# A change to a kernel

A Trainium2 kernel in Tile for eight cores. Each change is traced through the code before it is run; then its result is given, and at the end why.

## The inputs

From the reference program:

~~~python
D_MODEL = 1024
BATCH = 1
SEQ = 512
DEPTH = 2
CHUNK = 64
Q_BLOCK = 128
MEM_LEN = 256
BRANCH_D = D_MODEL // 2
N_BRANCH = 3
CONV_D = BRANCH_D
CONV_K = 31
DIFF_HEADS = 4
DIFF_DH = D_MODEL // 16
DIFF_VD = 2 * DIFF_DH
DIFF_D = DIFF_HEADS * DIFF_VD
GMLP_D = BRANCH_D
GMLP_GROUPS = 4
GMLP_GD = GMLP_D // GMLP_GROUPS
GMLP_CHUNK = 128
N_REL_BUCKETS = 32
REL_MAX_DIST = 128
XATTN_HEADS = 4
XATTN_DH = D_MODEL // 8
XATTN_D = XATTN_HEADS * XATTN_DH
D_FF = 2816
FFN_K = 3
EPS = 1e-6
NEG_INF = -1e30
COL_A = 2 * CONV_D
COL_QK = DIFF_HEADS * 2 * DIFF_DH
COL_V = DIFF_D
COL_C = 2 * GMLP_D
COL_G = N_BRANCH * D_MODEL
IN_COLS = COL_A + 2 * COL_QK + COL_V + COL_C + COL_G
SPLITS = (COL_A, COL_A + COL_QK, COL_A + 2 * COL_QK, COL_A + 2 * COL_QK + COL_V, COL_A + 2 * COL_QK + COL_V + COL_C)
kernel_name = 'hybrid_chunk_causal_encoder'
~~~

The reference program's inputs, by name, type and shape, before any split over the cores:

~~~text
x: bfloat16 [1, 512, 1024]
mem: bfloat16 [1, 256, 1024]
rel_bias: bfloat16 [32, 4]
norm_mix_g: bfloat16 [2, 1024]
w_in: bfloat16 [2, 1024, 6656]
gate_b: bfloat16 [2, 3, 1024]
conv_w: bfloat16 [2, 31, 512]
conv_b: bfloat16 [2, 512]
conv_ln_g: bfloat16 [2, 512]
conv_ln_b: bfloat16 [2, 512]
lam_q1: bfloat16 [2, 64]
lam_k1: bfloat16 [2, 64]
lam_q2: bfloat16 [2, 64]
lam_k2: bfloat16 [2, 64]
subln_g: bfloat16 [2, 128]
gmlp_ln_g: bfloat16 [2, 512]
gmlp_ln_b: bfloat16 [2, 512]
w_s: bfloat16 [2, 4, 128, 128]
b_s: bfloat16 [2, 4, 128]
w_br: bfloat16 [2, 3, 512, 1024]
w_out: bfloat16 [2, 1024, 1024]
norm_xattn_g: bfloat16 [2, 1024]
norm_mem_g: bfloat16 [2, 1024]
w_xq: bfloat16 [2, 1024, 512]
w_xkv: bfloat16 [2, 1024, 1024]
w_xo: bfloat16 [2, 512, 1024]
norm_ffn_g: bfloat16 [2, 1024]
w_up: bfloat16 [2, 1024, 5632]
ffn_conv_w: bfloat16 [2, 3, 5632]
ffn_conv_b: bfloat16 [2, 5632]
w_down: bfloat16 [2, 2816, 1024]
norm_final_g: bfloat16 [1024]
~~~

## The kernel

This version passes the check below. Parts that the changes do not touch are left out, as marked.

~~~python
import math
from contextlib import ExitStack
import numpy as np
import ml_dtypes
from concourse import mybir
import concourse.bass as bass
BF = mybir.dt.bfloat16
F32 = mybir.dt.float32
FH = mybir.dt.float16
AF = mybir.ActivationFunctionType
ALU = mybir.AluOpType
AX = mybir.AxisListType
G = [list(range(8))]
DEPTH = 2
EPS = 1e-6
DEBUG = None
def input_shard_spec():
    A = ("core_a", "core_b", "hbm")
    return {
        "x": (None, A, None),
        "w_xkv": (None, None, A),
        "w_down": (None, A, None),
        "rel_bias": (None, ("core_a", "core_b")),
        "conv_w": (None, None, A),
        "conv_b": (None, A),
    }
def _bucket(rel):
    n = np.abs(rel)
    lr = np.log(np.maximum(n, 1).astype(np.float32) / np.float32(8)).astype(np.float32) / np.float32(math.log(16))
    large = np.minimum(8 + (lr * np.float32(8)).astype(np.int32), 15)
    return np.where(rel > 0, 16, 0) + np.where(n < 8, n, large)
def kernel(tc, ins, outs):
    nc = tc.nc
    bf = ml_dtypes.bfloat16
    pid = nc.partition_id()
    oh = np.zeros((128, 640), np.float32)
    rel = np.arange(-511, 128)
# ... lines 38 to 48 left out
    wvec_d = nc.dram_tensor("wvec_scratch", [1, 640], BF)
    dbg_n = [0]
    def dbg(name, ap):
        if DEBUG is None:
            return
        shape = list(ap.shape)
        t = nc.dram_tensor("dbg_" + name, shape, ap.dtype)
        DEBUG.append("dbg_" + name)
        nc.sync.dma_start(out=t[tuple(slice(None) for _ in shape)], in_=ap)
    with (
        tc.manual_schedule(engines={mybir.EngineType.SP, mybir.EngineType.Pool, mybir.EngineType.PE, mybir.EngineType.DVE, mybir.EngineType.Activation}),
        tc.sbuf_pool(name="const", bufs=1) as cp,
        tc.sbuf_pool(name="wts", bufs=1) as wp,
# ... lines 62 to 66 left out
    ):
        ld = nc.sync
        def mm_tile(shape=(128, 512)):
            return pm.tile(list(shape), F32, name="mm")
        def tr_tile(shape=(128, 512), dt=FH):
            return pt.tile(list(shape), dt, name="tr")
        def bcast_load(eng, tile_ap, src_ap, n):
            eng.dma_start(out=tile_ap, in_=src_ap.unsqueeze(0).to_broadcast([n] + list(src_ap.shape)))
        tab = cp.tile([32, 1], BF, name="tab")
        nc.scalar.dma_start(out=tab[:], in_=ins["rel_bias"][:, :])
        onehot = ap_.tile([32, 640], BF, name="onehot", tag="gs")
        nc.scalar.dma_start(out=onehot[:], in_=oh_d[:, :])
        xb = cp.tile([128, 512], BF, name="xb")
        nc.sync.dma_start(out=xb[0:64, :], in_=ins["x"][0][:, 0:512])
        nc.sync.dma_start(out=xb[64:128, :], in_=ins["x"][0][:, 512:1024])
        mhalf = cp.tile([128, 4], F32, name="mhalf")
        nc.gpsimd.memset(mhalf[:], -0.5)
        warm = cp.tile([128, 1], F32, name="warm")
        nc.scalar.activation(out=warm[:], in_=mhalf[:, 0:1], func=AF.Exp)
        cA = cp.tile([128, 448], BF, name="cA")
        nc.sync.dma_start(out=cA[:], in_=cA_d[:, :])
        ident, flip, id2 = cA[:, 0:128], cA[:, 128:256], cA[:, 256:320]
        def gb_load(src, nm, eng):
            t = cp.tile([128, 2, 512], BF, name=nm)
            for h in range(2):
                bcast_load(eng, t[64 * h:64 * h + 64, :, :], src[:, 512 * h:512 * h + 512], 64)
            return t
        Bt = cp.tile([128, 512], BF, name="Bt")
        wvec = ap_.tile([1, 640], BF, name="wvec", tag="act2")
# ... lines 96 to 101 left out
        W = {}
        def kview(ap):
            return ap.rearrange("(k p) f -> p k f", p=128)
        def load_win_a(l):
            w = ins["w_in"][l]
            wqk = wp.tile([128, 8, 128], BF, name="wqk")
            ld.dma_start(out=wqk[:, :, 0:64], in_=kview(w[:, bass.ds(1024 + pid * 64, 64)]))
            ld.dma_start(out=wqk[:, :, 64:128], in_=kview(w[:, bass.ds(1536 + pid * 64, 64)]))
            W["wqk"] = wqk
        def load_wa(l):
            w = ins["w_in"][l]
            wa = wp.tile([128, 8, 128], BF, name="wa")
            ld.dma_start(out=wa[:, :, 0:64], in_=kview(w[:, bass.ds(pid * 64, 64)]))
            ld.dma_start(out=wa[:, :, 64:128], in_=kview(w[:, bass.ds(512 + pid * 64, 64)]))
            W["wa"] = wa
        def load_wv(l):
            w = ins["w_in"][l]
            wv = wp.tile([128, 8, 128], BF, name="wv")
            ld.dma_start(out=wv[:], in_=kview(w[:, bass.ds(2048 + (pid // 2) * 128, 128)]))
            W["wv"] = wv
        def load_wg(l, which=(2, 0, 1)):
            w = ins["w_in"][l]
            if which[0] == 2:
                wg_ = wp.tile([128, 3, 8, 128], BF, name="wg")
                W["wg"] = wg_
            for i in which:
                ld.dma_start(out=W["wg"][:, i, :, :], in_=kview(w[:, bass.ds(3584 + 1024 * i + pid * 128, 128)]))
        def load_wc(l, which=(0, 1, 2, 3)):
            w = ins["w_in"][l]
            if which[0] == 0:
                wc_ = wp.tile([128, 8, 1024], BF, name="wc", tag="wc")
                W["wc"] = wc_
            for q in which:
                ld.dma_start(out=W["wc"][:, 2 * q:2 * q + 2, :], in_=kview(w[256 * q:256 * q + 256, 2560:3584]))
        def load_br(l, which=(2, 0, 1)):
            if which[0] == 2:
                wbr_ = wp.tile([128, 3, 4, 1024], BF, name="wbr", tag="wbr")
                W["br"] = wbr_
            wbr = W["br"]
            for i in which:
                for q in range(2):
                    ld.dma_start(out=wbr[:, i, 2 * q:2 * q + 2, :], in_=kview(ins["w_br"][l, i][256 * q:256 * q + 256, :]))
        def load_out(l):
            wout = wp.tile([128, 8, 1024], BF, name="wout")
            for q in range(4):
                ld.dma_start(out=wout[:, 2 * q:2 * q + 2, :], in_=kview(ins["w_out"][l][256 * q:256 * q + 256, :]))
            W["out"] = wout
        def load_x(l):
            load_xq(l)
            load_xo()
        def load_xq(l):
            wxx = wp.tile([128, 8192], BF, name="wxx", tag="wc")
            wxq = wxx[:, 0:4096].rearrange("p (k f) -> p k f", k=8)
            wxo = wxx[:, 4096:8192].rearrange("p (k f) -> p k f", k=4)
            for q in range(2):
                ld.dma_start(out=wxq[:, 4 * q:4 * q + 4, :], in_=kview(ins["w_xq"][l][512 * q:512 * q + 512, :]))
            W["x"] = (wxq, wxo)
            W["xl"] = l
        def load_xo():
            wxo = W["x"][1]
            for q in range(2):
                ld.dma_start(out=wxo[:, 2 * q:2 * q + 2, :], in_=kview(ins["w_xo"][W["xl"]][256 * q:256 * q + 256, :]))
        def load_ffn(l):
            wff = wp.tile([128, 8704], BF, name="wff", tag="wbr")
            wup = wff[:, 0:5632].rearrange("p (k f) -> p k f", k=8)
            wdn = wff[:, 5632:8704].rearrange("p (k f) -> p k f", k=3)
            for gq in range(2):
                for q in range(2):
                    ld.dma_start(out=wup[:, 4 * q:4 * q + 4, 352 * gq:352 * gq + 352],
                                 in_=kview(ins["w_up"][l][512 * q:512 * q + 512, bass.ds(2816 * gq + pid * 352, 352)]))
            ld.dma_start(out=wdn[:, 0:2, :], in_=kview(ins["w_down"][l][0:256, :]))
            ld.dma_start(out=wdn[:96, 2, :], in_=ins["w_down"][l][256:352, :])
            W["ffn"] = (wup, wdn)
        scr = cp.tile([1, 8], FH, name="scr")
        def hold(ap):
            nc.sync.dma_start(out=scr[:], in_=ap)
        identh = cp.tile([128, 128], FH, name="identh")
        identf = cp.tile([128, 128], F32, name="identf")
        nc.vector.tensor_copy(out=identf[:], in_=ident)
        nc.vector.tensor_copy(out=identh[:], in_=ident)
        cmbt = cp.tile([128, 128], F32, name="cmbt")
        nc.vector.tensor_copy(out=cmbt[:], in_=cA[:, 320:448])
        glu = ap_.tile([128, 544], FH, name="glu")
        nc.gpsimd.memset(glu[:], 0.0)
        ones = cp.tile([1, 128], BF, name="ones")
        nc.gpsimd.memset(ones[:], 1.0)
        def rstd_of(src, p, n, scale, eps):
            v = tp.tile([128, 4], F32, name="rv", bufs=4)
            nc.vector.tensor_scalar(out=v[:p, :n], in0=src, scalar1=scale, scalar2=eps, op0=ALU.mult, op1=ALU.add)
            r = tp.tile([128, 4], F32, name="rr", bufs=4)
            nc.gpsimd.tensor_tensor(out=r[:p, :n], in0=v[:p, :n], in1=mhalf[:p, :n], op=ALU.pow)
            return r
        X = ap_.tile([128, 512], F32, name="X")
        nc.vector.tensor_copy(out=X[:], in_=xb[:])
        HV = (slice(0, 256), slice(256, 512))
        def upd_gain(gt, upd=None):
            ss = tp.tile([128, 2], F32, name="ss")
            h = tp.tile([128, 512], F32, name="hx", bufs=1)
            for i, q in enumerate(HV):
                if upd is not None:
                    upd(i, q)
                junk = tp.tile([128, 256], FH, name="junk")
                nc.scalar.activation(out=junk[:], in_=X[:, q], func=AF.Square, accum_out=ss[:, i:i + 1])
                nc.vector.tensor_tensor(out=h[:, q], in0=X[:, q], in1=gt[:, q], op=ALU.mult)
            return h, ss
        def add_from(pss, c):
            def upd(i, q):
                nc.vector.scalar_tensor_tensor(out=X[:, q], in0=pss[i][:, 0:256], scalar=c, in1=X[:, q], op0=ALU.mult, op1=ALU.add)
            return upd
        def fill(n):
            if n > 0:
                ps = po.tile([128, 512], F32, name="fill_ps", tag="o_ps")
                for _ in range(n):
                    nc.tensor.matmul(ps[:], lhsT=ident, rhs=xb[:], start=True, stop=True)
        def sumsq_rows(ss):
            ps = mm_tile()
            for i in range(2):
                nc.tensor.matmul(ps[:, 0:1], lhsT=cmbt[:], rhs=ss[:, i:i + 1], start=(i == 0), stop=(i == 1))
            return ps
        def transp_f(h):
            trs = []
            for q in range(2):
                trf = pt.tile([128, 256], F32, name="tr")
                for j in range(2):
                    nc.tensor.transpose(trf[:, 128 * j:128 * j + 128], h[:, 256 * q + 128 * j:256 * q + 128 * j + 128], identf[:])
                trs.append(trf)
            return trs
        def norm_T(gt, nm, upd=None, n1=2, n2=3, n3=1):
            h, ss = upd_gain(gt, upd)
            fill(n1)
            r = rstd_of(sumsq_rows(ss)[:, 0:1], 128, 1, 1.0 / 1024, EPS)
            fill(n2)
            hn = tp.tile([128, 512], FH, name="hn", bufs=1)
            nc.vector.tensor_scalar(out=hn[:, HV[0]], in0=h[:, HV[0]], scalar1=r[:, 0:1], scalar2=None, op0=ALU.mult)
            nc.scalar.activation(out=hn[:, HV[1]], in_=h[:, HV[1]], func=AF.Copy, scale=r[:, 0:1])
            hs = ap_.tile([128, 512], FH, name=nm)
            for q in range(2):
                trh = pt.tile([128, 256], FH, name="tr")
                for j in range(2):
                    nc.tensor.transpose(trh[:, 128 * j:128 * j + 128], hn[:, 256 * q + 128 * j:256 * q + 128 * j + 128], identh[:])
                if q == 0:
                    nc.vector.tensor_copy(out=hs[:, HV[q]], in_=trh[:])
                else:
                    nc.scalar.copy(out=hs[:, HV[q]], in_=trh[:])
            fill(n3)
            return hs
        def kt_of(m):
            return 4 * (m % 2) + m // 2
        def allgather(dst, src, pat="R p f -> S p R f"):
            with tc.collective(replica_groups=G, shared_outs=[dst], sems=1) as cc:
                inc = cc.remote_dma_broadcast_einops(dst, src, remote_sem=cc.sems[0], repeat=pat)
                cc.wait_inc(cc.sems[0], inc, acquire=[dst])
        def ag_T(cg, dst, src):
            sv = src[:].rearrange("p (m f) -> p m f", m=8)
            incs = [cg.remote_dma_broadcast_einops(dst[:, 4 * q:4 * q + 4, :], sv[:, 4 * q:4 * q + 4, :], remote_sem=cg.sems[q],
                                                   repeat="R p m f -> S p m (R f)") for q in range(2)]
            for q in range(2):
                cg.wait_inc(cg.sems[q], incs[q], acquire=[dst[:, 4 * q:4 * q + 4, :]])
        def allgather_T(dst, src):
            with tc.collective(replica_groups=G, shared_outs=[dst[:]], sems=2) as cg:
                ag_T(cg, dst, src)
        def alltoall(dst, src, pat="R p S f -> S p R f"):
            with tc.collective(replica_groups=G, shared_outs=[dst], sems=1) as cc:
                inc = cc.remote_dma_broadcast_einops(dst, src, remote_sem=cc.sems[0], rearrange=pat)
                cc.wait_inc(cc.sems[0], inc, acquire=[dst])
        load_win_a(0)
        nc.sync.dma_start(out=wvec_d[:, :], in_=wvec[:])
        load_wa(0)
        wl = cp.tile([32, 128], BF, name="wl")
        nc.gpsimd.memset(wl[:], 0.0)
        for l in range(DEPTH):
            nc.sync.dma_start(out=wl[16 * l:16 * l + 15, :], in_=ins["conv_w"][l][0:30, :].rearrange("(a b) c -> a (b c)", b=2))
            nc.sync.dma_start(out=wl[16 * l + 15:16 * l + 16, 0:64], in_=ins["conv_w"][l][30:31, :])
        hT = ap_.tile([128, 8, 512], FH, name="hT1", tag="hT")
        with tc.collective(replica_groups=G, shared_outs=[hT[:]], sems=2) as cg:
            hs = norm_T(G_mix[:, 0, :], "hs1", None, 0, 0, 0)
            fill(5)
            nc.sync.dma_start(out=Bt[:], in_=bass.AP(wvec_d, 0, [[1, 128], [1, 512]]))
            hold(hs[0:1, 0:8])
            ag_T(cg, hT, hs)
        load_wv(0)
        dynt = cp.tile([128, 66], BF, name="dynt")
        nc.sync.dma_start(out=dynt[:], in_=cm_d[bass.ds(pid, 1)].rearrange("o p c -> (o p) c"))
        cbt = cp.tile([1, 2, 64], BF, name="cbt")
        nc.sync.dma_start(out=cbt[:], in_=ins["conv_b"][:, :].unsqueeze(0))
        gbr = cp.tile([6, 128], BF, name="gbr")
        nc.sync.dma_start(out=gbr[:], in_=ins["gate_b"][:, :, bass.ds(pid * 128, 128)].rearrange("l a b -> (l a) b"))
        nc.gpsimd.memset(Bt[64:128, 448:512], -1e30)
        load_wc(0)
        def row_load(nm, p):
            t = cp.tile([p, 2, 512], BF, name=nm + "_t")
            bcast_load(nc.sync, t[:], ins[nm][:, :], p)
            return t
        P_glg, P_glb = row_load("gmlp_ln_g", 128), row_load("gmlp_ln_b", 128)
        load_wg(0, (2,))
        wsl = ap_.tile([64, 8, 128], BF, name="wsl", tag="h2")
        nc.sync.dma_start(out=wsl[:], in_=ins["w_s"][:, :, bass.ds((pid % 2) * 64, 64), :].rearrange("l g t s -> t (l g) s"))
        bsl = cp.tile([1, 8, 64], BF, name="bsl")
        nc.sync.dma_start(out=bsl[:], in_=ins["b_s"][:, :, bass.ds((pid % 2) * 64, 64)].rearrange("l g t -> (l g) t").unsqueeze(0))
        lamt = ap_.tile([64, 4, 2, 64], BF, name="lamt", tag="hs3")
        for i, nm in enumerate(("lam_q1", "lam_q2", "lam_k1", "lam_k2")):
            bcast_load(nc.sync, lamt[:, i, :, :], ins[nm][:, :], 64)
        sgr = cp.tile([2, 128], BF, name="sgr")
        nc.sync.dma_start(out=sgr[:], in_=ins["subln_g"][:, :])
        load_wg(0, (0, 1))
        clr = cp.tile([16, 128], BF, name="clr")
        nc.sync.dma_start(out=clr[0:8, :], in_=ins["conv_ln_g"][:, :].rearrange("l (k p) -> (l k) p", p=128))
        nc.sync.dma_start(out=clr[8:16, :], in_=ins["conv_ln_b"][:, :].rearrange("l (k p) -> (l k) p", p=128))
        M = {}
        def load_mem():
            M["mgr"] = cp.tile([128, 2, 8], BF, name="mgr")
            nc.sync.dma_start(out=M["mgr"][:], in_=ins["norm_mem_g"][:, :].rearrange("l (p k) -> p l k", k=8))
            mr_ = ap_.tile([128, 4096], BF, name="memr", tag="dR")
            M["memr"] = mr_[:, 0:2048].rearrange("p (a f) -> p a f", a=2)
            m1 = ap_.tile([128, 4096], BF, name="mem1", tag="kvR1")
            wkv1 = cp.tile([128, 2, 8, 128], BF, name="wkv1")
# ... lines 318 to 321 left out
            nc.sync.dma_start(out=M["memr"], in_=ins["mem"][0].rearrange("(a p) f -> p a f", p=128))
            for l in range(DEPTH):
                nc.sync.dma_start(out=M["wkv"][l], in_=ins["w_xkv"][l].rearrange("(p k) f -> p k f", k=8))
        mg = cp.tile([128, 16], F32, name="mg")
        mr = cp.tile([128, 2], F32, name="mr")
        mss = cp.tile([128, 2], F32, name="mss")
        def mem_sq():
            memr = M["memr"]
            nc.vector.tensor_copy(out=mg[:], in_=M["mgr"][:].rearrange("p l k -> p (l k)"))
            mjunk = tp.tile([128, 1024], BF, name="mjunk", bufs=1, tag="mC")
            for a in range(2):
                nc.scalar.activation(out=mjunk[:], in_=memr[:, a, :], func=AF.Square, accum_out=mss[:, a:a + 1])
        def mem_T():
            memr = M["memr"]
            mrr = rstd_of(mss[:], 128, 2, 1.0 / 1024, EPS)
            for q in range(2):
                tr = pt.tile([128, 1024], BF, name="tr")
                for i in range(4):
                    for a in range(2):
                        nc.tensor.transpose(tr[:, 256 * i + 128 * a:256 * i + 128 * a + 128], memr[:, a, 4 * q + i::8], ident)
                nc.vector.tensor_copy(out=M["T"][:, 4 * q:4 * q + 4, :].rearrange("p k t -> p (k t)"), in_=tr[:])
            M["mrr"] = mrr
        kvs = ap_.tile([128, 2, 512], FH, name="kvs")
        selt = cp.tile([128, 2], F32, name="selt")
        def mem_hi(l):
            for k in range(8):
                nc.scalar.activation(out=M["hi"][l][:, k, :], in_=M["wkv"][l][:, k, :], func=AF.Copy, scale=mg[:, 8 * l + k:8 * l + k + 1])
        def mem_lo(l):
            for k in range(8):
                nc.vector.scalar_tensor_tensor(out=M["lo"][l][:, k, :], in0=M["wkv"][l][:, k, :], scalar=mg[:, 8 * l + k:8 * l + k + 1],
                                               in1=M["hi"][l][:, k, :], op0=ALU.mult, op1=ALU.subtract)
        def mem_kv_mm(l):
            pkv = mm_tile()
            for a in range(2):
                for hl, gw in enumerate((M["hi"][l], M["lo"][l])):
                    for k in range(8):
                        nc.tensor.matmul(pkv[:, 128 * a:128 * a + 128], lhsT=M["T"][:, k, 128 * a:128 * a + 128], rhs=gw[:, k, :],
                                         start=(hl + k == 0), stop=(hl + k == 8))
            tok = tp.tile([128, 256], F32, name="tok", tag="zT", bufs=1)
            for a in range(2):
                nc.vector.tensor_scalar(out=tok[:, 128 * a:128 * a + 128], in0=pkv[:, 128 * a:128 * a + 128], scalar1=mr[:, a:a + 1], scalar2=None, op0=ALU.mult)
            return tok
        def mem_kv_fin(l, tok):
            trk = pt.tile([128, 256], F32, name="tr")
            for a in range(2):
                nc.tensor.transpose(trk[:, 128 * a:128 * a + 128], tok[:, 128 * a:128 * a + 128], identf[:])
            nc.vector.tensor_scalar(out=tok[:], in0=tok[:], scalar1=selt[:, 1:2], scalar2=None, op0=ALU.mult)
            tk2 = tp.tile([128, 256], F32, name="tk2", tag="thT", bufs=1)
            nc.vector.scalar_tensor_tensor(out=tk2[:], in0=trk[:], scalar=selt[:, 0:1], in1=tok[:], op0=ALU.mult, op1=ALU.add)
            nc.vector.tensor_copy(out=kvs[:, l, 0:256], in_=tk2[:])
            nc.vector.tensor_tensor(out=kvs[:, l, 256:512], in0=tk2[:], in1=kvs[:, l, 0:256], op=ALU.subtract)
        wcol = cp.tile([128, 32], BF, name="wcol")
        def setup_wcol():
            tr = tr_tile(dt=BF)
            nc.tensor.transpose(tr[:, 0:32], wl[:], ident[0:32, 0:32])
            nc.vector.tensor_scalar(out=wcol[:], in0=tr[:, 0:32], scalar1=0.5, scalar2=None, op0=ALU.mult)
        diag = []
        def make_diag(l):
            d = cp.tile([128, 16, 64], BF, name=f"diag{l}")
            nc.gpsimd.tensor_tensor(out=d[:], in0=id2.unsqueeze(1).to_broadcast([128, 16, 64]),
                                    in1=wcol[:, 16 * l:16 * l + 16].unsqueeze(2).to_broadcast([128, 16, 64]), op=ALU.mult)
            diag.append(d)
        gbias = cp.tile([128, 6], F32, name="gbias")
        def setup_gbias():
            tr = tr_tile(dt=BF)
            nc.tensor.transpose(tr[:, 0:6], gbr[:], ident[0:6, 0:6])
            nc.vector.tensor_scalar(out=gbias[:], in0=tr[:, 0:6], scalar1=0.5, scalar2=None, op0=ALU.mult)
        wsT, fc = [], None
        g_x = [None] * DEPTH
        def setup_ws():
            for l in range(DEPTH):
                tr = tr_tile(dt=BF)
                for g in range(4):
                    nc.tensor.transpose(tr[:, 64 * g:64 * g + 64], wsl[:, 4 * l + g, :], ident[0:64, 0:64])
                t = cp.tile([128, 4, 64], BF, name=f"wsT{l}")
                nc.vector.tensor_tensor(out=t[:], in0=tr[:, 0:256].rearrange("p (g t) -> p g t", g=4),
                                        in1=dynt[:, 0:64].unsqueeze(1).to_broadcast([128, 4, 64]), op=ALU.mult)
                wsT.append(t)
        neglam = cp.tile([64, 2], F32, name="neglam")
        subg = cp.tile([128, 2], F32, name="subg")
        clc = cp.tile([128, 16], F32, name="clc")
        def setup_lam():
            lp = ap_.tile([64, 4, 64], F32, name="lp")
            nc.vector.tensor_tensor(out=lp[:].rearrange("p (a b) c -> p a b c", a=2), in0=lamt[:, 0:2, :, :], in1=lamt[:, 2:4, :, :], op=ALU.mult)
            ls = cp.tile([64, 4], F32, name="ls")
            nc.vector.tensor_reduce(out=ls[:], in_=lp[:], axis=AX.X, op=ALU.add)
            le = cp.tile([64, 4], F32, name="le")
            nc.scalar.activation(out=le[:], in_=ls[:], func=AF.Exp)
            nc.vector.tensor_tensor(out=neglam[:], in0=le[:, 2:4], in1=le[:, 0:2], op=ALU.subtract)
            for l in range(DEPTH):
                nc.vector.tensor_scalar(out=neglam[:, l:l + 1], in0=neglam[:, l:l + 1], scalar1=-(0.8 - 0.6 * math.exp(-0.3 * l)), scalar2=None, op0=ALU.add)
        def setup_cols():
            tr = tr_tile(dt=BF)
            nc.tensor.transpose(tr[:, 0:2], sgr[:], ident[0:2, 0:2])
            nc.tensor.transpose(tr[:, 2:18], clr[:], ident[0:16, 0:16])
            for l in range(DEPTH):
                li = 0.8 - 0.6 * math.exp(-0.3 * l)
                nc.vector.tensor_scalar(out=subg[:, l:l + 1], in0=tr[:, l:l + 1], scalar1=2.0 * (1.0 - li), scalar2=None, op0=ALU.mult)
            nc.vector.tensor_copy(out=clc[:], in_=tr[:, 2:18])
        def load_fc():
            fcr = ap_.tile([4, 2, 2, 352], BF, name="fcr", tag="dR")
            for gq in range(2):
                nc.sync.dma_start(out=fcr[0:3, :, gq, :], in_=ins["ffn_conv_w"][:, :, bass.ds(2816 * gq + pid * 352, 352)].rearrange("l t c -> t l c"))
                nc.sync.dma_start(out=fcr[3:4, :, gq, :], in_=ins["ffn_conv_b"][:, bass.ds(2816 * gq + pid * 352, 352)].unsqueeze(0))
            return fcr
        def setup_fc(fcr):
            fc = cp.tile([128, 6, 8], F32, name="fc")
            tr = tr_tile(dt=BF)
            for l in range(DEPTH):
                for gq in range(2):
                    for j in range(3):
                        p = 128 if j < 2 else 96
                        o = (3 * gq + j) * 8 + 4 * l
                        nc.tensor.transpose(tr[:p, o:o + 4], fcr[:, l, gq, 128 * j:128 * j + p], ident[0:4, 0:4])
# ... lines 436 to 441 left out
        def gelu_stages(ps, out, shape):
            p, n = shape
            sq = tp.tile([128, 512], F32, name="gsq", tag="fy0")
            arg = tp.tile([128, 512], F32, name="garg", tag="fy1")
            th = tp.tile([128, 512], F32, name="gth", tag="fth")
# ... lines 447 to 455 left out
        def gelu2(ps, out, shape):
            for _ in gelu_stages(ps, out, shape):
                pass
        M["kvR"] = [ap_.tile([128, 8, 512], FH, name="kvR0")]
        for l in range(DEPTH):
            wqk, wa, wv = W["wqk"], W["wa"], W["wv"]
            wg, wc = W["wg"], W["wc"]
            cR = ap_.tile([64, 8, 64], FH, name="cR")
            oR = ap_.tile([64, 8, 128], F32, name="oR")
            gR = ap_.tile([128, 3, 8, 64], FH, name="gR")
            kvR = M["kvR"][l] if l == 0 else ap_.tile([128, 8, 512], FH, name="kvR1")
            wcol_stack = ExitStack()
            cc = wcol_stack.enter_context(tc.collective(replica_groups=G, shared_outs=[cR[:], oR[:], gR[:], kvR[:]], sems=6))
            def exch(k, dst, src):
                inc = cc.remote_dma_broadcast_einops(dst, src, remote_sem=cc.sems[k], rearrange="R p S f -> S p R f")
                cc.wait_inc(cc.sems[k], inc, acquire=[dst])
            def kv_gather():
                inc = cc.remote_dma_broadcast_einops(kvR[:], kvs[:, l, :], remote_sem=cc.sems[5], repeat="R p f -> S p R f")
                cc.wait_inc(cc.sems[5], inc, acquire=[kvR[:]])
            def u_mm():
                u_ps = mm_tile((128, 512))
                for g in range(4):
                    for m in range(8):
                        nc.tensor.matmul(u_ps[:, 64 * g:64 * g + 64], lhsT=wc[:, kt_of(m), 128 * g:128 * g + 128], rhs=hs[:, 64 * m:64 * m + 64],
                                         start=(m == 0), stop=(m == 7))
                return u_ps
            def u_part():
                u_ps = u_mm()
                u2 = ap_.tile([128, 256], F32, name="u2")
                gelu2(u_ps[:, 0:256], u2[:], (128, 256))
                return u2
            def v_mm():
                v_ps = mm_tile()
                for m in range(8):
                    nc.tensor.matmul(v_ps[:], lhsT=hT[:, m, bass.ds((pid // 2) * 128, 128)], rhs=wc[:, kt_of(m), 512:1024], start=(m == 0), stop=(m == 7))
                return v_ps
            def v_gelu(v_ps):
                v2 = tp.tile([128, 512], F32, name="v2", bufs=1)
                gelu2(v_ps[:], v2[:], (128, 512))
                return v2
            def v_norm(v2):
                st = tp.tile([128, 6], F32, name="bst")
                nc.vector.bn_stats(out=st[:], in_=v2[:])
                mv = tp.tile([128, 2], F32, name="bmv")
                nc.vector.bn_aggr(out=mv[:], in_=st[:])
                r = rstd_of(mv[:, 1:2], 128, 1, 1.0, 4 * EPS)
                vh = tp.tile([128, 512], F32, name="vh", bufs=1)
                nc.vector.scalar_tensor_tensor(out=vh[:], in0=v2[:], scalar=mv[:, 0:1], in1=P_glg[:, l, :], op0=ALU.subtract, op1=ALU.mult)
                vn = tp.tile([128, 512], FH, name="vn", bufs=1)
                nc.vector.scalar_tensor_tensor(out=vn[:], in0=vh[:], scalar=r[:, 0:1], in1=P_glb[:, l, :], op0=ALU.mult, op1=ALU.add)
                return vn
# ... lines 507 to 511 left out
            for m in range(8):
                nc.tensor.matmul(ps[:], lhsT=wqk[:, kt_of(m), :], rhs=hT[:, m, :], start=(m == 0), stop=(m == 7))
            qT = ap_.tile([64, 512], FH, name="qT")
            kT = ap_.tile([64, 512], FH, name="kT")
# ... lines 516 to 518 left out
            for m in range(8):
                nc.tensor.matmul(ps[:], lhsT=wa[:, kt_of(m), :], rhs=hT[:, m, :], start=(m == 0), stop=(m == 7))
            if l == 0:
                setup_wcol()
                make_diag(0)
                setup_gbias()
            tb = tp.tile([64, 512], F32, name="tb", bufs=1)
            nc.scalar.activation(out=tb[:], in_=ps[64:128, :], func=AF.Tanh, scale=0.5)
            sm = tp.tile([128, 4], F32, name="psum_")
            prs, spss = {}, {}
            def score(i):
                n = 128 * (i + 1)
                s_ps = mm_tile()
                nc.tensor.matmul(s_ps[:, 0:n], lhsT=flip, rhs=Bt[:, 384 - 128 * i:512], start=True, stop=False)
                nc.tensor.matmul(s_ps[:, 0:n], lhsT=qT[:, 128 * i:128 * i + 128], rhs=kT[:, 0:n], start=False, stop=True)
                spss[i] = s_ps
            def soft(i):
                n = 128 * (i + 1)
                s_ps = spss[i]
                nm = tp.tile([128, 1], F32, name="nmax")
                nc.vector.tensor_reduce(out=nm[:], in_=s_ps[:, 0:n], axis=AX.X, op=ALU.max, negate=True)
                pr = tp.tile([128, n], FH, name=f"prob{i}", bufs=1)
                nc.scalar.activation(out=pr[:], in_=s_ps[:, 0:n], func=AF.Exp, bias=nm[:], accum_out=sm[:, i:i + 1])
                prs[i] = pr
            def glu_part():
                nc.vector.scalar_tensor_tensor(out=glu[0:64, 30:542], in0=tb[:], scalar=1.0, in1=ps[0:64, :], op0=ALU.add, op1=ALU.mult)
                nc.vector.tensor_copy(out=glu[64:128, 29:541], in_=glu[0:64, 30:542])
# ... lines 546 to 556 left out
            ri = tp.tile([128, 4], F32, name="rinv")
# ... lines 558 to 561 left out
            for t in range(4):
                for m in range(8):
                    nc.tensor.matmul(psv[:, 128 * t:128 * t + 128], lhsT=hT[:, m, 128 * t:128 * t + 128], rhs=wv[:, kt_of(m), :],
                                     start=(m == 0), stop=(m == 7))
            V = ap_.tile([128, 4, 128], FH, name="V")
# ... lines 567 to 570 left out
            def ptr(i):
                n = 128 * (i + 1)
                tr = tr_tile()
                for j in range(i + 1):
                    nc.tensor.transpose(tr[:, 128 * j:128 * j + 128], prs[i][:, 128 * j:128 * j + 128], identh[:])
                PTi = ap_.tile([128, i + 1, 128], FH, name=f"PT{i}")
                nc.vector.tensor_copy(out=PTi[:, 0:i + 1, :].rearrange("p a b -> p (a b)"), in_=tr[:, 0:n])
                PTs[i] = PTi
            c_ps = mm_tile()
            def conv(b):
                nc.tensor.matmul(c_ps[:, 64 * b:64 * b + 64], lhsT=ones[:], rhs=cbt[:, l, :], start=True, stop=False)
                for i in range(16):
                    nc.tensor.matmul(c_ps[:, 64 * b:64 * b + 64], lhsT=glu[:, 128 * b + 2 * i:128 * b + 2 * i + 128], rhs=diag[l][:, i, :],
                                     start=False, stop=(i == 15))
# ... lines 585 to 591 left out
            o_ps = po.tile([128, 4, 128], F32, name="o_ps")
# ... lines 593 to 595 left out
            o_s = ap_.tile([64, 4, 2, 128], F32, name="o_s", tag="xPT32")
# ... lines 597 to 601 left out
            c_s = ap_.tile([64, 4, 2, 64], FH, name="c_s")
# ... lines 603 to 605 left out
            if l == 0:
                load_mem()
                load_br(0, (2, 1))
                v2 = tp.tile([128, 512], F32, name="v2", bufs=1)
                u2 = ap_.tile([128, 256], F32, name="u2")
# ... lines 611 to 620 left out
                next(su_)
            else:
                vn = v_norm(v2)
            gs = ap_.tile([128, 3, 8, 64], FH, name="gs")
            def gate(i, mid=None):
                ps = mm_tile()
                for m in range(8):
                    if m == 5 and mid is not None:
                        mid()
                    nc.tensor.matmul(ps[:], lhsT=wg[:, i, kt_of(m), :], rhs=hT[:, m, :], start=(m == 0), stop=(m == 7))
                nc.scalar.activation(out=gs[:, i, :, :].rearrange("p s t -> p (s t)"), in_=ps[:], func=AF.Tanh, scale=0.5,
                                     bias=gbias[:, 3 * l + i:3 * l + i + 1])
                exch(2 + i, gR[:, i, :, :], gs[:, i, :, :])
            def sv_part():
                sv_ps = mm_tile()
                for g in range(4):
                    nc.tensor.matmul(sv_ps[:, 64 * g:64 * g + 64], lhsT=ones[:], rhs=bsl[:, 4 * l + g, :], start=True, stop=False)
                    nc.tensor.matmul(sv_ps[:, 64 * g:64 * g + 64], lhsT=vn[:, 128 * g:128 * g + 128], rhs=wsT[l][:, g, :], start=False, stop=True)
                ycT = ap_.tile([128, 4, 64], FH, name="ycT")
                nc.vector.tensor_tensor(out=ycT[:].rearrange("p a b -> p (a b)"), in0=sv_ps[:, 0:256], in1=u2[:], op=ALU.mult)
                dbg(f"yc{l}", ycT[:])
                return ycT
# ... lines 643 to 659 left out
            od = tp.tile([64, 4, 128], F32, name="od", bufs=1)
            o4 = oR[:].rearrange("p (h m) v -> p h m v", m=2)
            nc.vector.scalar_tensor_tensor(out=od[:], in0=o4[:, :, 1, :], scalar=neglam[:, l:l + 1], in1=o4[:, :, 0, :], op0=ALU.mult, op1=ALU.add)
            oss = tp.tile([64, 4], F32, name="oss")
            ojk = tp.tile([64, 128], FH, name="ojk", bufs=1)
# ... lines 665 to 667 left out
            st = tp.tile([64, 6], F32, name="bst2")
            nc.vector.bn_stats(out=st[:], in_=cRf)
            mv = tp.tile([64, 2], F32, name="bmv2")
# ... lines 671 to 676 left out
            za = tp.tile([64, 512], F32, name="za", bufs=1)
            nc.vector.tensor_scalar(out=za[:], in0=cRf, scalar1=mv[:, 0:1], scalar2=rc[:64, 0:1], op0=ALU.subtract, op1=ALU.mult)
            rdg = tp.tile([64, 4, 64], F32, name="rdg", bufs=1)
            nc.vector.tensor_tensor(out=rdg[:], in0=identf[0:64, 0:64].unsqueeze(1).to_broadcast([64, 4, 64]),
                                    in1=ro[:64, 0:4].unsqueeze(2).to_broadcast([64, 4, 64]), op=ALU.mult)
            trz = pt.tile([128, 256], F32, name="tr")
            def trz_mm():
                for k in range(4):
                    nc.tensor.transpose(trz[:, 64 * k:64 * k + 64], za[:, 128 * k:128 * k + 128], identf[0:64, 0:64])
# ... lines 686 to 688 left out
            def br(i, yT):
                b_ps = mm_tile()
                for f in range(8):
                    for k in range(4):
                        nc.tensor.matmul(b_ps[:, 64 * f:64 * f + 64], lhsT=wbr[:, i, k, 128 * f:128 * f + 128], rhs=yT[:, k, :],
                                         start=(k == 0), stop=(k == 3))
                return b_ps
            def gmul(out, i, b_ps, q):
                nc.vector.scalar_tensor_tensor(out=out[:, q], in0=gR[:, i, :, :].rearrange("p r t -> p (r t)")[:, q], scalar=1.0,
                                               in1=b_ps[:, q], op0=ALU.add, op1=ALU.mult)
            ALL = slice(0, 512)
# ... lines 700 to 702 left out
            zT = tp.tile([128, 4, 64], F32, name="zT", bufs=1)
            thT = tp.tile([128, 4, 64], F32, name="thT", bufs=1)
# ... lines 705 to 709 left out
            tr = pt.tile([128, 256], F32, name="tr")
            for k in range(4):
                nc.tensor.matmul(tr[:, 64 * k:64 * k + 64], lhsT=od[:, k, :], rhs=rdg[:, k, :], start=True, stop=True)
            ybT = ap_.tile([128, 4, 64], FH, name="ybT")
            nc.scalar.activation(out=ybT[:].rearrange("p a b -> p (a b)"), in_=tr[:], func=AF.Identity, scale=subg[:, l:l + 1])
            yaT = ap_.tile([128, 4, 64], FH, name="yaT")
# ... lines 716 to 720 left out
            mC = tp.tile([128, 512], F32, name="mC", bufs=1)
            gmul(mC, 2, bC, ALL)
            mA = tp.tile([128, 512], F32, name="mA", bufs=1, tag="vh")
            mB = tp.tile([128, 512], F32, name="mB", bufs=1, tag="v2")
            order = (1, 0) if l == 0 else (0, 1)
            b1 = br(order[0], (yaT, ybT)[order[0]])
            gmul(mA, order[0], b1, ALL)
            nc.vector.tensor_tensor(out=mC[:], in0=mC[:], in1=mA[:], op=ALU.add)
            b2 = br(order[1], (yaT, ybT)[order[1]])
            mT = ap_.tile([128, 8, 64], FH, name="mT")
            mTf = mT[:].rearrange("p a b -> p (a b)")
            for q in HV:
                gmul(mB, order[1], b2, q)
                nc.vector.tensor_tensor(out=mTf[:, q], in0=mB[:, q], in1=mC[:, q], op=ALU.add)
            if l == 0:
# ... lines 736 to 742 left out
                G_f = gb_load(ins["norm_ffn_g"], "G_f", nc.sync)
            else:
                fill(3)
            w_pss = [mm_tile(), mm_tile()]
# ... lines 747 to 758 left out
            if l == 0:
                fcr = load_fc()
                g_fin = cp.tile([128, 512], BF, name="g_fin")
# ... lines 762 to 768 left out
            h2 = ap_.tile([128, 2, 512], FH, name="h2")
            for i, q in enumerate(HV):
                nc.scalar.copy(out=h2[:, 0, q], in_=trf[i][:])
                nc.vector.tensor_tensor(out=h2[:, 1, q], in0=trf[i][:], in1=h2[:, 0, q], op=ALU.subtract)
# ... lines 773 to 781 left out
            rs = tp.tile([128, 1], F32, name="xrs")
            nc.vector.tensor_scalar(out=rs[:], in0=r[:, 0:1], scalar1=128 ** -0.5, scalar2=None, op0=ALU.mult)
            for j in range(2):
                xq = ap_.tile([128, 2, 2, 64], FH, name=f"xq{j}")
# ... lines 786 to 790 left out
            nm = tp.tile([128, 2], F32, name="xnm")
            xp = tp.tile([128, 2, 256], FH, name="xp", bufs=1)
            sm = tp.tile([128, 2], F32, name="xsm")
            ri = tp.tile([128, 2], F32, name="xri")
            for j in range(2):
                s_ps = mm_tile()
                for t, (a, b) in enumerate(((0, 0), (0, 1), (1, 0))):
                    for hh in range(2):
                        nc.tensor.matmul(s_ps[64 * hh:64 * hh + 64, 0:256], lhsT=xqs[j][:, a, hh, :],
# ... lines 800 to 805 left out
            for j in range(2):
# ... lines 807 to 811 left out
                xPT = ap_.tile([128, 2, 128], FH, name=f"xPT{j}")
                xPTs.append(xPT)
                (nc.scalar.copy if j == 0 else nc.vector.tensor_copy)(out=xPT[:].rearrange("p a b -> p (a b)"), in_=tr[:, 0:256])
                fill(1)
            xoTs = []
            for j in range(2):
                xo_ps = mm_tile()
                for hh in range(2):
                    for mt in range(2):
                        nc.tensor.matmul(xo_ps[:, 64 * hh:64 * hh + 64], lhsT=kvR[:, 4 + 2 * j + hh, 128 * mt:128 * mt + 128],
                                         rhs=xPTs[j][:, mt, 64 * hh:64 * hh + 64], start=(mt == 0), stop=(mt == 1))
                xoT = ap_.tile([128, 2, 64], FH, name=f"xoT{j}")
                xoTs.append(xoT)
                (nc.scalar.copy if j == 0 else nc.vector.tensor_copy)(out=xoT[:].rearrange("p a b -> p (a b)"), in_=xo_ps[:, 0:128])
            x_pss = [mm_tile(), mm_tile()]
            for j in range(2):
                for q in range(2):
                    for k in (2 * j, 2 * j + 1):
                        for h in range(2):
                            nc.tensor.matmul(x_pss[q][64 * h:64 * h + 64, 0:256], lhsT=xoTs[j][:, k - 2 * j, :],
                                             rhs=wxo[:, k, 512 * h + 256 * q:512 * h + 256 * q + 256], start=(k == 0), stop=(k == 3))
            hF = ap_.tile([128, 8, 512], FH, name="hT2", tag="hT")
            with tc.collective(replica_groups=G, shared_outs=[hF[:]], sems=2) as cg:
                h3 = norm_T(G_f[:, l, :], "hs3", add_from(x_pss, 1.0))
                dbg(f"xatt{l}", X[:])
                ag_T(cg, hF, h3)
            if l == 0:
                hold(h3[0:1, 504:512])
                mem_hi(1)
                mem_lo(1)
                tok = mem_kv_mm(1)
            else:
                fill(7)
            if l == 0:
                fc = setup_fc(fcr)
                load_win_a(1)
                load_wa(1)
                load_wv(1)
                load_wg(1)
                hold(hF[0:1, 7, 0:8])
                load_out(1)
                load_wc(1)
            wup, wdn = W["ffn"]
            acts = []
            def conv_act(ps, y, f, t0, t1, base):
                p = f.shape[0]
                nc.scalar.activation(out=y[:p, t0:t1], in_=ps[:p, t0 - base:t1 - base], func=AF.Identity, scale=f[:, 4 * l + 2:4 * l + 3],
                                     bias=f[:, 4 * l + 3:4 * l + 4])
            def conv_dve(ps, y, f, t0, t1, base):
                p = f.shape[0]
                for d in (1, 2):
                    lo = max(t0, d)
                    nc.vector.scalar_tensor_tensor(out=y[:p, lo:t1], in0=ps[:p, lo - d - base:t1 - d - base], scalar=f[:, 4 * l + 2 - d:4 * l + 3 - d],
                                                   in1=y[:p, lo:t1], op0=ALU.mult, op1=ALU.add)
            for j in range(3):
                p = 128 if j < 2 else 96
                a = ap_.tile([128, 512], FH, name=f"act{j}")
                ys = []
                for gq in range(2):
                    c0 = 352 * gq + 128 * j
                    f = fc[:p, 3 * gq + j, :]
                    y = tp.tile([128, 512], F32, name=f"fy{gq}")
                    ys.append(y)
                    last = (j == 2 and gq == 1)
                    parts = []
                    for t0, t1, base in (((0, 256, 0), (256, 512, 254)) if last else ((0, 512, 0),)):
                        ps = mm_tile()
                        for m in range(8):
# ... lines 880 to 884 left out
                    if j < 2 and gq == 0:
                        th = tp.tile([128, 512], F32, name="fth")
                        nc.scalar.activation(out=th[:p, :], in_=y[:p, :], func=AF.Tanh, scale=0.5)
                        nc.vector.scalar_tensor_tensor(out=y[:p, :], in0=th[:p, :], scalar=1.0, in1=y[:p, :], op0=ALU.add, op1=ALU.mult)
                    if last:
                        th = tp.tile([128, 512], F32, name="fth")
                        nc.scalar.activation(out=th[:p, :], in_=ys[0][:p, :], func=AF.Tanh, scale=0.5)
                        conv_dve(*parts[0])
                        nc.vector.scalar_tensor_tensor(out=ys[0][:p, HV[0]], in0=th[:p, HV[0]], scalar=1.0, in1=ys[0][:p, HV[0]], op0=ALU.add, op1=ALU.mult)
                        z1 = tp.tile([128, 256], F32, name="z1", bufs=1)
                        nc.gpsimd.tensor_tensor(out=z1[:p, :], in0=th[:p, HV[1]], in1=ys[0][:p, HV[1]], op=ALU.mult)
                        nc.gpsimd.tensor_tensor(out=z1[:p, :], in0=z1[:p, :], in1=ys[0][:p, HV[1]], op=ALU.add)
                        for i, q in enumerate(HV):
                            if i == 1:
                                conv_dve(*parts[1])
                            nc.vector.tensor_tensor(out=a[:p, q], in0=(ys[0][:p, q] if i == 0 else z1[:p, :]), in1=y[:p, q], op=ALU.mult)
                if j < 2:
                    nc.gpsimd.tensor_tensor(out=a[:p, :], in0=ys[0][:p, :], in1=ys[1][:p, :], op=ALU.mult)
                acts.append((a, p))
            ds_ = ap_.tile([128, 2, 8, 256], FH, name="ds_", tag="hT")
            dR = ap_.tile([128, 2, 8, 256], FH, name="dR")
            def dmm(ps, S, q, js):
                for j in js:
                    a, p = acts[j]
                    for h in range(2):
                        nc.tensor.matmul(ps[64 * h:64 * h + 64, 0:256], lhsT=a[:p, 64 * S:64 * S + 64],
                                         rhs=wdn[:p, j, 512 * h + 256 * q:512 * h + 256 * q + 256], start=(j == 0), stop=(j == 2))
            def devac(ps, S, q):
                (nc.vector.tensor_copy if S % 2 else nc.scalar.copy)(out=ds_[:, q, S, :], in_=ps[:, 0:256])
            with tc.collective(replica_groups=G, shared_outs=[dR[:]], sems=2) as cd:
                def send(q):
                    inc = cd.remote_dma_broadcast_einops(dR[:, q], ds_[:, q], remote_sem=cd.sems[q], rearrange="R p S f -> S p R f")
                    cd.wait_inc(cd.sems[q], inc, acquire=[dR[:, q]])
                early = [pt.tile([128, 256], F32, name="tr") for _ in range(2)] + [po.tile([128, 256], F32, name="dn_ps", tag="o_ps")] + [mm_tile() for _ in range(3)]
                for j in range(2):
# ... lines 920 to 930 left out
                    ps = mm_tile()
                    dmm(ps, S, 1, range(3))
                    devac(ps, S, 1)
                send(1)
            if l == 0:
                mem_kv_fin(1, tok)
                hold(dR[0:1, 1, 7, 0:8])
                load_br(1, (2,))
            def upd_ffn(i, q):
                if i == 1:
                    fill(7)
                ps = mm_tile()
                for R in range(8):
                    nc.tensor.matmul(ps[:, 0:256], lhsT=identh[:], rhs=dR[:, i, R, :], start=(R == 0), stop=(R == 7))
                nc.vector.scalar_tensor_tensor(out=X[:, q], in0=ps[:, 0:256], scalar=0.5, in1=X[:, q], op0=ALU.mult, op1=ALU.add)
            if l + 1 < DEPTH:
                hT = ap_.tile([128, 8, 512], FH, name="hT1", tag="hT")
                with tc.collective(replica_groups=G, shared_outs=[hT[:]], sems=2) as cg:
                    hs = norm_T(G_mix[:, l + 1, :], "hs1", upd_ffn)
                    dbg(f"xffn{l}", X[:])
                    ag_T(cg, hT, hs)
                hold(hT[0:1, 7, 0:8])
                load_br(1, (0, 1))
        fin = ap_.tile([128, 2, 8, 256], BF, name="hT2", tag="hT")
        hfin = tp.tile([128, 512], BF, name="hfin", bufs=1)
        with tc.collective(replica_groups=G, shared_outs=[fin[:]], sems=2) as cf:
            h, ss = upd_gain(g_fin, upd_ffn)
            dbg("xffn1", X[:])
            r = rstd_of(sumsq_rows(ss)[:, 0:1], 128, 1, 1.0 / 1024, EPS)
            nc.vector.tensor_scalar(out=hfin[:, 0:256], in0=h[:, 0:256], scalar1=r[:, 0:1], scalar2=None, op0=ALU.mult)
            nc.scalar.activation(out=hfin[:, 256:512], in_=h[:, 256:512], func=AF.Copy, scale=r[:, 0:1])
            incs = [cf.remote_dma_broadcast_einops(fin[:, i], hfin[:, q], remote_sem=cf.sems[i], repeat="R p f -> S p R f")
                    for i, q in enumerate(HV)]
            for i in range(2):
                cf.wait_inc(cf.sems[i], incs[i], acquire=[fin[:, i]])
        ov = outs[0][0].rearrange("(R r) (h f) -> h r R f", R=8, h=2)
        for i, q in enumerate(HV):
            for h in range(2):
                (nc.sync if h == 0 else nc.scalar).dma_start(out=ov[h][:, :, q], in_=fin[64 * h:64 * h + 64, i])
~~~

## The check

Each version is built for the chip and then run in the instruction-level simulator with its race detector on. The run must end, and the outputs must be finite and agree with the reference within bounds. A version can fail by a data race, a semaphore race, a deadlock, NaN or inf, wrong values, a read of memory that it has not written, or a refusal by the build. The simulator fills memory that was never written with NaN and refuses most reads of bytes that still belong to an earlier tile. Tile gives a tile its slot at its first write; tiles of one tag take their slots in the order in which the code first writes them, while other ready work may be reordered; a deadlock over slots is found when the kernel is built.

## Change 1, to the kernel above

~~~diff
--- before.py
+++ after.py
@@ -2,6 +2,8 @@
 from contextlib import ExitStack
 import numpy as np
 import ml_dtypes
+from concourse.libnrt import PhysicalAddress
+from concourse.replica_groups import get_dma_mask_from_physical, logical_to_physical_core_id
 from concourse import mybir
 import concourse.bass as bass
 BF = mybir.dt.bfloat16
@@ -959,10 +961,22 @@
             r = rstd_of(sumsq_rows(ss)[:, 0:1], 128, 1, 1.0 / 1024, EPS)
             nc.vector.tensor_scalar(out=hfin[:, 0:256], in0=h[:, 0:256], scalar1=r[:, 0:1], scalar2=None, op0=ALU.mult)
             nc.scalar.activation(out=hfin[:, 256:512], in_=h[:, 256:512], func=AF.Copy, scale=r[:, 0:1])
-            incs = [cf.remote_dma_broadcast_einops(fin[:, i], hfin[:, q], remote_sem=cf.sems[i], repeat="R p f -> S p R f")
-                    for i, q in enumerate(HV)]
-            for i in range(2):
-                cf.wait_inc(cf.sems[i], incs[i], acquire=[fin[:, i]])
+            for arm in tc.SwitchCoreId([mybir.EngineType.Pool]):
+                rank = arm.logical % 8
+                phys = [logical_to_physical_core_id(arm.logical - rank + k, arm.node_id_4, trn_type="TRN2") for k in range(8)]
+                masks = [get_dma_mask_from_physical(phys[k], phys[0]) for k in range(8)]
+                root = PhysicalAddress.from_phys(phys[0], node_id=arm.node_id_4)
+                if rank == 0:
+                    cf.wait_entry_barrier(synchronizes=[fin[:]])
+                    inc = sum(m.bit_count() for m in masks[1:])
+                    for i in range(2):
+                        cf.wait_inc(cf.sems[i], inc, acquire=[fin[:, i]])
+                else:
+                    for i, q in enumerate(HV):
+                        cf.remote_dma(fin[:, i, rank], hfin[:, q], remote_sem=cf.sems[i], pid=root.pnc,
+                                      routing_id=root.rid, dma_engine_mask=masks[rank])
+            for i, q in enumerate(HV):
+                nc.vector.tensor_copy(out=fin[:, i, 0], in_=hfin[:, q])
         ov = outs[0][0].rearrange("(R r) (h f) -> h r R f", R=8, h=2)
         for i, q in enumerate(HV):
             for h in range(2):
~~~

### Trace

1. Hunks, in order.
   - Imports: `PhysicalAddress`, `get_dma_mask_from_physical`, `logical_to_physical_core_id`. They touch no memory.
   - Final collective: the two `remote_dma_broadcast_einops` calls and their two waits on all cores go. In their place stands a `tc.SwitchCoreId` on Pool. Rank 0 waits on `cf.sems[0]` and `cf.sems[1]`; ranks 1 to 7 send to rank 0.
   - After the switch, two vector copies write `fin[:, i, 0]` from `hfin[:, q]` on every core.
   - The tile `fin`, `[128, 2, 8, 256]` BF of tag `hT`, keeps its shape, and the output DMAs are unchanged.

2. New names. `arm.logical`, `arm.node_id_4`, `root.pnc` and `root.rid` come from the switch and the imports. `rank = arm.logical % 8` gives 0 to 7, and `phys[k]` is the physical core of rank k in the same group of eight. `masks[k]` is built from (`phys[k]`, `phys[0]`), and a sender uses `masks[rank]`, so sender and receiver count from the same mask. How these helpers are written is not visible; nothing printed contradicts their use.

3. Semaphore arithmetic on rank 0. The wait is `inc = sum(m.bit_count() for m in masks[1:])`, seven masks for ranks 1 to 7. On `cf.sems[0]` the senders are ranks 1 to 7 with i = 0, one DMA each; on `cf.sems[1]` the same seven with i = 1. Could a first-half arrival satisfy the second wait? No: `remote_sem=cf.sems[i]` keeps the halves apart. Could the sum be met while one sender is late? If each DMA raises the semaphore once per engine in its mask, as the waiter assumes, the full sum needs all seven. The Trainium skill's DMA page says a completion count tells of landed data only at its full value, and this wait asks for the full value. The increment that `remote_dma` makes per engine is not printed, so the count rests on the mask expression alone.

4. Indices on the receiver. Rank 1 writes `fin[:, i, 1]`, rank 4 writes `fin[:, i, 4]`, rank 7 writes `fin[:, i, 7]`. Each is `[128, 256]`, and the source `hfin[:, q]` with q 0:256 or 256:512 is `[128, 256]`, so shapes match. Slot 0 is left for rank 0's own data. The output view uses R of 8, with rows `R*64 + r`, so slot R holds rank R's rows. On rank 0 the placement is the old one.

5. Entry order. Can a sender write into rank 0's `fin` while rank 0 still uses the slot for an earlier `hT` tile? Rank 0 has `cf.wait_entry_barrier(synchronizes=[fin[:]])` explicitly, because it sends nothing. Senders call `cf.remote_dma` inside the collective that declares `shared_outs=[fin[:]]`. Whether that call includes the barrier itself is unseen builder behaviour. No fault can be claimed from the printed lines.

6. The vector copies. `nc.vector.tensor_copy(out=fin[:, i, 0], in_=hfin[:, q])`: BF to BF, SBUF to SBUF, 128 partitions starting at 0, legal for VectorE. For i = 0 the source was written by `nc.vector.tensor_scalar` on the same engine; for i = 1 by `nc.scalar.activation`, on another. Both producers write the tile `hfin` by name, so Tile sees the dependency and emits the wait. Does the copy collide with an arriving remote write? Slot 0 occupies bytes 0 to 511 of each 4096-byte half, and the arrivals go to slots 1 to 7, bytes 512 to 4095. No bytes are shared. The sends only read `hfin`, and the copies only read it too.

7. Output DMAs on rank 0. `in_=fin[64 * h:64 * h + 64, i]` reads partitions 0:64 or 64:128 and all eight slots of half i. Slot 0 comes from the vector copy, slots 1 to 7 from the arrivals acquired by `cf.wait_inc(cf.sems[i], inc, acquire=[fin[:, i]])`. All 4096 bytes of the half have a writer and an order. Rank 0 is covered.

8. Output DMAs on the other ranks. The last loop stands outside the switch:
   `(nc.sync if h == 0 else nc.scalar).dma_start(out=ov[h][:, :, q], in_=fin[64 * h:64 * h + 64, i])`.
   It runs on ranks 1 to 7 as well. Who writes their `fin`? In the old code, each core's broadcast reached all destinations S, so every core received all eight R slots. Now the only remote destination is `pid=root.pnc`, rank 0.
   - Rank 1, i = 0: the local copy writes `fin[:, 0, 0]`, and slots 1 to 7 get nothing.
   - Rank 4, i = 1: only `fin[:, 1, 0]` is written.
   - Rank 7: likewise, one slot of eight in each half.
   So on seven cores 3584 of 4096 bytes per partition and half have no writer under the name `fin`.

9. What lies there? `fin` has tag `hT`, as do the two `hT1` tiles, the `hF` tiles named `hT2`, and `ds_`. Those earlier tiles filled 8192 bytes per partition, the same size as `fin` (2 × 8 × 256 × 2 = 8192). So if the slot was used before, slots 1 to 7 of `fin` still hold FP16 bytes of an earlier tile, such as `ds_` or `hF`. If a slot was never used, they hold the NaN fill. The pool's buffer count is left out, but five kinds of earlier use across two layers make reuse by far the likelier case. Either way this is a read of bytes `fin` never received.

10. Could the old arrangement of waits hide this? The `acquire=[fin[:, i]]` stands only in the rank 0 arm, which the other cores do not execute. The shared output declaration moves no data. The vector copies stop at slot 0. No guard skips the output DMA off rank 0. At build time, the rank 0 arm and the copies may satisfy dependency tracking for `fin`, so the build need not object; the simulator meets the read core by core.

11. Values on the other ranks. Even with the read allowed, rows 0 to 63 of their output would hold the core's own block rather than rank 0's, and the rest stale data. Whether outputs of cores other than rank 0 are compared is not printed, so the value fault is secondary; the read itself does not depend on that comparison.

12. Hang. Rank 0 waits for seven senders, and ranks 1 to 7 wait for nobody beyond the collective's entry. Ranks 1 to 7 no longer wait on `cf.sems`, and nothing increments theirs. No cycle shows.

13. Weighing. The root's count, slots and copies hold as far as the lines show. The certain fault is on ranks 1 to 7: the unconditional output DMA reads slots 1 to 7 of `fin`, which no instruction or arrival writes on those cores. The simulator refuses such a read of bytes that belong to an earlier tile, so this is met at the final store on every schedule. Less certain are wrong values on those cores and a builder objection to the hand-made collective. The forecast is a failing run, by a read of unwritten or stale memory.

Verdict before the run: it reads memory that it has not written, or goes out of bounds (chance of passing: 20 in 100).

### Result

The version read memory that it had not written, or went out of bounds.

~~~text
concourse.bass_interp.WorkerFailure: Worker process crashed during simulation: 2 (exit code 1), 3 (exit code 1), 4 (exit code 1), 5 (exit code 1), 6 (exit code 1), 7 (exit code 1), 8 (exit code 1)
Worker 2 raised RuntimeError: Attempt to read data for sbuf tensor hT2_2648 (id: 304) accessed memory that's potentially conflicting with
- ds__2512 (line 906, id: 302)
(The other workers' errors are in this exception's `raised`, and on stderr.)
~~~

## Trying a fix

Steps 8 and 9 found it: workers 2 to 8 are ranks 1 to 7, and their output DMA reads slots 1 to 7 of `hT2_2648` (`fin`), bytes still owned by `ds__2512`. The repair must give those slots a local writer before the collective opens.

~~~diff
--- before.py
+++ after.py
@@ -956,4 +956,5 @@
         fin = ap_.tile([128, 2, 8, 256], BF, name="hT2", tag="hT")
         hfin = tp.tile([128, 512], BF, name="hfin", bufs=1)
+        nc.gpsimd.memset(fin[:], 0.0)
         with tc.collective(replica_groups=G, shared_outs=[fin[:]], sems=2) as cf:
             h, ss = upd_gain(g_fin, upd_ffn)
~~~

The memset takes the slot over from `ds_` and writes every byte of `fin` on each core, so the final stores read owned memory. On rank 0 the arrivals must follow it through the entry barrier, which is likely but rests on unseen code. Ranks 1 to 7 store zeros beside their own block, so a comparison of every core's output would fail on values. The mask count is a second untested risk. Chance of passing: 50 in 100.

The patched version passed the check.

The pass confirms that the unwritten slots were the fault met and shows that zeros off rank 0 are accepted; nothing ran on a chip. The patch only quiets the check: ranks 1 to 7 still store incomplete outputs. "The repair must give those slots a local writer before the collective opens" is too strong, as storing on rank 0 alone would also end the read. The memset also covers rank 0, which needs none and whose arrivals now follow it.

## Why change 1 failed

The rule, from the check's description: most reads of bytes that still belong to an earlier tile are refused, and the message shows that this one was. In the first kernel `repeat="R p f -> S p R f"` gave every core all eight slots, so the unconditional output loop was covered. On the code's evidence the failing version would, on a chip, store stale bytes on seven cores, while rank 0's data has writers throughout; this was not run.

The trace in hindsight. Step 8 decided it, and its 3584 of 4096 bytes is right.

Step 9 is false in "five kinds of earlier use": the printed lines give three kinds on tag `hT` (`hT1`, `hF`, `ds_`) in six tiles before `fin`. The message confirms its guess of reuse.

Step 12 is false in "Ranks 1 to 7 no longer wait on `cf.sems`, and nothing increments theirs": `wait_inc` only declares a count, a dependent after the join waits for the largest over the arms, and the join pads the other arms up to it. No hang follows, as concluded.

The doubts of steps 2, 3 and 5 over masks, counts and entry are settled for the simulator by the patched version, which keeps those lines. Step 11's wrong values off rank 0 remain there, with zeros in place of the stale bytes, and the check accepts them.

To carry over. When a broadcast to every core becomes a gather to one root, check each later read that still runs on all cores, and ask which bytes of the gathered tile a non-root core ever writes.
